# A change to a kernel

A Trainium2 kernel in Tile. Each change is traced through the code before it is run; then its result is given, and at the end why.

## The inputs

From the reference program:

~~~python
D_MODEL = 2048
BATCH = 1
SEQ = 256
DEPTH = 1
N_BRANCH = 4
BRANCH_W = 512
ML_HEADS = 4
ML_DQK = 64
ML_DV = 128
ML_CHUNK = 128
ML_CONV = 3
ATT_WINDOW = (128, 512, 2048)
ATT_DIL = (1, 4, 16)
ATT_NGROUP = 3
ATT_HEADS = 8
ATT_DH = 64
ATT_W = ATT_NGROUP * ATT_HEADS * ATT_DH
SG_CHUNK = 128
SG_GROUPS = 4
SG_DG = BRANCH_W // SG_GROUPS
POOL_WINDOWS = (2, 4, 8, 16)
POOL_DG = BRANCH_W // len(POOL_WINDOWS)
N_EGROUPS = 4
EXP_PER_GROUP = 8
N_EXPERTS = N_EGROUPS * EXP_PER_GROUP
TOP_K = 2
D_EXPERT = 512
MOE_BLOCK = 128
ALPHA = (2.0 * DEPTH) ** 0.25
BETA = (8.0 * DEPTH) ** -0.25
LN_EPS = 1e-5
NEG = -1e30
IN_SIZES = (ML_HEADS * ML_DQK, ML_HEADS * ML_DQK, ML_HEADS * ML_DV, ML_HEADS * ML_DV, 2 * 2 * ML_HEADS,
            ATT_W, ATT_W, ATT_W, BRANCH_W, BRANCH_W, BRANCH_W)
D_IN = sum(IN_SIZES)
IN_SPLITS = tuple(int(c) for c in np.cumsum(IN_SIZES)[:-1])
kernel_name = "hybrid_bidir_mlstm_dilattn_sgmlp_pool_hmoe"
_first_inputs = setup_inputs
~~~

The reference program's inputs, by name, type and shape:

~~~text
x: float32 [1, 256, 2048]
w_in: float32 [1, 2048, 7696]
ml_conv_w: float32 [1, 3, 512]
ml_gate_b: float32 [1, 2, 2, 4]
ml_norm_w: float32 [1, 512]
sg_ln_g: float32 [1, 512]
sg_ln_b: float32 [1, 512]
sg_w: float32 [1, 4, 128, 128]
sg_b: float32 [1, 4, 128]
pool_w: float32 [1, 4, 128, 128]
pool_scale: float32 [1, 512]
w_gate: float32 [1, 2048, 8192]
b_gate: float32 [1, 8192]
w_branch: float32 [1, 4, 512, 2048]
w_out: float32 [1, 2048, 2048]
ln1_g: float32 [1, 2048]
ln1_b: float32 [1, 2048]
w_router_group: float32 [1, 2048, 4]
b_router_group: float32 [1, 4]
w_router_expert: float32 [1, 2048, 32]
b_router_expert: float32 [1, 32]
w_exp_gate: float32 [1, 32, 2048, 512]
w_exp_up: float32 [1, 32, 2048, 512]
w_exp_down: float32 [1, 32, 512, 2048]
ln2_g: float32 [1, 2048]
ln2_b: float32 [1, 2048]
~~~

## The kernel

This version passes the check below. Parts that the changes do not touch are left out, as marked.

~~~python
from contextlib import ExitStack
from itertools import count
import concourse.bass as bass
import concourse.tile as tile
from concourse import mybir
from concourse.bass import ds
from concourse.masks import make_identity
from concourse._compat import with_exitstack
F32 = mybir.dt.float32
F32R = mybir.dt.float32r
I32 = mybir.dt.int32
BF = mybir.dt.bfloat16
AF = mybir.ActivationFunctionType
OP = mybir.AluOpType
AX = mybir.AxisListType.X
PSUM = bass.MemoryType.PSUM
P = 128
T = 256
D = 2048
KT = D // P
NB = 4
NE = 32
CAP = 64
DE = 512
ALPHA = 2.0 ** 0.25
EPS = 1e-5
NEG = -1e30
MQ, MV, MO, AQ, AK, AV, SU, SV, PP = 0, 512, 1024, 1552, 3088, 4624, 6160, 6672, 7184
KC = 2
RAWN, SPLN = 6, 3
IN_ORDER = [MQ, MV, MO, SU, SV, PP] + [c + 512 * g for c in (AV, AK, AQ) for g in range(3)]
MIXERS = 0, 2, 3, 1
RINGS, LATE, RESIDUAL = (5, 8, 3, 1, 1), 8, 3
TURN = (0, 5), (1, 8), (2, 3), (3, 1), (4, 1)
LAST = (0, 512), (512, 512), (1024, 512), (1536, 256), (1792, 256)
EARLY = 25, 40, 3
AHEAD = (0, 6, 12), (0, 6, 12), (0, 8), ()
START = 40
@with_exitstack
def kernel_body(ctx: ExitStack, tc: tile.TileContext, a, out):
    nc = tc.nc
    V, S, G, PE = nc.vector, nc.scalar, nc.gpsimd, nc.tensor
    def pool(name, bufs=1, **kw):
        return ctx.enter_context(tc.tile_pool(name=name, bufs=bufs, **kw))
    loads_in_order = ExitStack()
    loads_in_order.enter_context(tc.manual_schedule(engines={mybir.EngineType.SP}))
    glob = pool("glob")
# ... lines 48 to 50 left out
    splp = dense.enter_context(tc.tile_pool(name="splp", bufs=SPLN))
    rawp = dense.enter_context(tc.tile_pool(name="rawp", bufs=RAWN))
    bigm = dense.enter_context(tc.tile_pool(name="bigm", bufs=1))
    big = bigx.enter_context(tc.tile_pool(name="big", bufs=1))
    pacc = pool("pacc", 2, space=PSUM)
    psm = pool("psm", 4, space=PSUM)
    def big_tile(tag, dt, name):
        return big.tile([P, 4096], dt, tag=tag, name=name)
    def mid_tile(tag, dt, name):
        return bigm.tile([P, 12 * T if tag[-1] == "a" else 4 * T + 8], dt, tag=tag, name=name)
    def sm(name):
        return psm.tile([P, 512], F32, tag="sm", name=name)
    def acc2(name):
        return pacc.tile([P, 1024], F32, tag="acc", name=name)
    bg = []
    def tick():
        while bg:
            try:
                next(bg[0])
                return
            except StopIteration:
                bg.pop(0)
    def drain():
        while bg:
            tick()
    zeros = splp.tile([P, P], mybir.dt.bfloat16, tag="lo", name="zeros")
# ... lines 77 to 81 left out
    xl = big_tile("b2", F32R, "xl").rearrange("p (k t) -> p k t", k=KT)
    def split(hi, lo, src):
        S.activation(hi, src, AF.Copy)
        V.tensor_tensor(lo, src, hi.bitcast(F32), op=OP.subtract)
    def load_x(k0, n):
        r = rawp.tile([P, n, T], F32, tag="raw", name="xraw")
        nc.sync.dma_start(r, a["xT"].rearrange("(p k) t -> p k t", p=P)[:, k0:k0 + n])
        split(xh[:, k0:k0 + n], xl[:, k0:k0 + n], r)
    def load_split(view, k0, c0, xload=False):
        w = 512
        r = rawp.tile([P, KC, w], F32, tag="raw", name="wraw")
        h = splp.tile([P, KC, w], F32R, tag="hi", name="whi")
        l = splp.tile([P, KC, w], F32R, tag="lo", name="wlo")
# ... lines 95 to 100 left out
        if xload and k0 == KT - 2 * KC:
            started.append(G.tensor_copy(glob.tile([1, 1], F32, name="mark"), r[0:1, 0, 0:1]).ins)
# ... lines 103 to 121 left out
    def side_load(dst, src):
        with tc.issue_after(started[0]):
            nc.gpsimd.dma_start(dst, src)
    def next_block():
        while len(ready) < SPLN - 1:
            spec = next(blocks, None)
            if spec is None:
                break
            ready.append(load_split(*spec))
        return ready.pop(0)
    def dense_T(nk, rh, rl):
        ps = acc2("ps_t")
        for k0 in range(0, nk, KC):
# ... lines 135 to 144 left out
        return ps
    def dense_N(nk, rh, rl, between=None, halves=False):
        ps = [acc2("ps_n")]
        if halves:
# ... lines 149 to 174 left out
    ident = glob.tile([P, P], F32, name="ident")
    epsc = glob.tile([P, 1], F32, name="epsc")
    cols = glob.tile([P, 116], F32, name="cols")
# ... lines 178 to 181 left out
    wr = glob.tile([P, KT, 36], F32, tag="wr", name="wr")
    wrs = glob.tile([P, 2, 36], F32, name="wrs")
    g1k = glob.tile([P, KT], F32, name="g1k")
    b1k = glob.tile([P, KT], F32, name="b1k")
    rbias = glob.tile([1, 36], F32, name="rbias")
    def constants():
# ... lines 188 to 190 left out
        rows = rawp.tile([116, P], F32, tag="raw", name="rows")
# ... lines 192 to 201 left out
    def router_constants():
# ... lines 203 to 210 left out
        ones = rawp.tile([P, P], F32, tag="raw", name="ones")
        G.memset(ones, 1.0)
        wtmp = rawp.tile([P, KT, 36], F32, tag="raw", name="wtmp")
# ... lines 214 to 226 left out
    vap = pool_x.enter_context(tc.tile_pool(name="vap", bufs=1, side="right"))
    va = vap.tile([P, 3, 2, 512], F32, name="va")
    mixx = ExitStack()
    mix = mixx.enter_context(tc.tile_pool(name="mix", bufs=1, side="right"))
# ... lines 231 to 238 left out
    def conv_silu():
        for m in range(4):
            V.tensor_scalar(qk[:, m], qkp[:, m, 0:256], convw[:, m:m + 1], None, op0=OP.mult)
            for j in (1, 2):
                V.scalar_tensor_tensor(qk[:, m], qkp[:, m, j:j + 256], convw[:, 4 * j + m:4 * j + m + 1], qk[:, m],
                                       op0=OP.mult, op1=OP.add)
            yield
        S.activation(m5[:, 1032:2056], m5[:, 1032:2056], AF.Silu)
        V.tensor_scalar(m5[:, 1032:1544], m5[:, 1032:1544], 0.125, None, op0=OP.mult)
    NR = 64
    rt_ = lambda n: mix.tile([NR, T], F32, tag=n, name=n)
    gs = mix.tile([16, T], F32, name="gs")
    wgr = mix.tile([P, KT, 16], F32, name="wgr")
    wgs = mix.tile([P, KT, 48], F32R, name="wgs")
# ... lines 253 to 259 left out
        pg = sm("ps_gates")
# ... lines 261 to 267 left out
    acol = mix.tile([P, 2, NR], F32, name="acol")
    fcol = mix.tile([P, 2, NR], F32, name="fcol")
    def mlstm():
        zi, zf = rt_("zi"), rt_("zf")
        gb = mix.tile([NR, 2], F32, name="gb")
# ... lines 273 to 284 left out
        S.activation(e, e, AF.Exp, scale=-1.0)
        V.tensor_scalar(w, e, 1.0, None, op0=OP.add)
        yield
        S.activation(y, w, AF.Ln)
        V.tensor_scalar(w, w, 1.0, None, op0=OP.subtract)
        V.tensor_scalar(den, w, 0.0, None, op0=OP.is_equal)
        V.tensor_tensor(w, w, den, op=OP.add)
        yield
        V.tensor_tensor(y, y, den, op=OP.add)
        V.reciprocal(w, w)
        V.tensor_tensor(y, y, w, op=OP.mult)
        V.tensor_tensor(y, y, e, op=OP.mult)
        yield
        lf = den
        V.scalar_tensor_tensor(lf, zf, 0.0, y, op0=OP.min, op1=OP.subtract)
# ... lines 300 to 304 left out
        on = rt_("e")
        G.memset(on, 1.0)
        bc = rt_("w")
        V.tensor_tensor_scan(bc, on, fl2, 0.0, op0=OP.mult, op1=OP.add)
        aa = zi2
        V.tensor_tensor(aa, zi2, bc, op=OP.subtract)
        yield
        mm = rt_("y")
        V.tensor_tensor_scan(mm, aa, aa, 0.0, op0=OP.max, op1=OP.max)
        flr = rt_("fl2")
        V.tensor_tensor(flr, bc, mm, op=OP.add)
        S.activation(flr, flr, AF.Exp, scale=-1.0)
# ... lines 317 to 322 left out
        nm2 = mix.tile([P, T], F32R, name="nm2")
        twohot = mix.tile([P, NR], F32R, name="twohot")
# ... lines 325 to 333 left out
        stat = mix.tile([P, 8, 6], F32, name="stat")
        mv = mix.tile([P, 8, 2], F32, name="mv")
        sT, pT = {}, {}
        def weights(h, d):
            if d == 0:
# ... lines 339 to 343 left out
                sT[h] = mix.tile([P, 2, T], F32, tag="sT", name="sT", bufs=2)
# ... lines 345 to 348 left out
            for s in range(2):
                lo, hi = (s * P, T) if d == 0 else (0, (s + 1) * P)
                e1 = mix.tile([P, T], F32, tag="e1", name="e1", bufs=4)
# ... lines 352 to 359 left out
        def values(h, d):
# ... lines 361 to 368 left out
            for t in range(2):
                o = psn[:, t * 129:(t + 1) * 129]
                dn = mix.tile([P, 1], F32, tag="dn", name="dn", bufs=4)
# ... lines 372 to 389 left out
        rstd = mix.tile([P, 8], F32, name="rstd")
# ... lines 391 to 397 left out
        for h in range(4):
# ... lines 399 to 402 left out
            yt = mix.tile([P, T], F32, tag="yt", name="yt", bufs=2)
            V.scalar_tensor_tensor(yt, pt[:, :T], mlnw[:, h:h + 1], so[:, h], op0=OP.mult, op1=OP.mult)
            split(yh[:, 0, h], yl[:, 0, h], yt)
    sgw = mix.tile([P, 4, P], F32, name="sgw")
    sgr = {n: mix.tile([P, 512], F32, name=n) for n in ("sg_ln_g", "sg_ln_b", "sg_b")}
    def sg_constants():
        side_load(sgw, a["sg_wT"])
        for n, dst in sgr.items():
            r = rawp.tile([1, 512], F32, tag="raw", name="sgrow")
            side_load(r, a[n].rearrange("(o c) -> o c", o=1))
            G.partition_broadcast(dst, r)
            yield
    def spatial_gating():
        sstat = mix.tile([P, 2, 6], F32, name="sstat")
        smv = mix.tile([P, 2, 2], F32, name="smv")
        srs = mix.tile([P, 2], F32, name="srs")
# ... lines 419 to 429 left out
        for g in range(4):
# ... lines 431 to 433 left out
            yt = mix.tile([P, T], F32, tag="yt", name="yt", bufs=2)
# ... lines 435 to 439 left out
    pw = mix.tile([P, 4, P], F32, name="pw")
    pp = mix.tile([P, 4, 272], F32, name="pp")
    def pooling():
        ti = mix.tile([P, T], F32, name="ti")
        with tc.issue_after(started[0]):
            G.iota(ti, pattern=[[1, T]], base=0, channel_multiplier=0, allow_small_or_imprecise_dtypes=True)
        for g in range(4):
            h = 1 << g
            cnt = mix.tile([P, T], F32, tag="cnt", name="cnt")
            ct = mix.tile([P, T], F32, tag="ct", name="ct")
# ... lines 450 to 455 left out
            while w < 2 * h:
                n -= w
                nx = mix.tile([P, 272], F32, tag="win", name="win", bufs=2)
# ... lines 459 to 461 left out
            dd = mix.tile([P, T], F32, tag="ct", name="dd")
# ... lines 463 to 467 left out
            yt = mix.tile([P, T], F32, tag="yt", name="yt", bufs=2)
# ... lines 469 to 497 left out
    def v_rows(g, vT):
        for s in range(2):
            pt = sm("pt_v")
            for m in range(4):
                PE.transpose(pt[:, m * P:(m + 1) * P], vT[:, m, s * P:(s + 1) * P], ident)
            S.activation(va[:, g, s], pt, AF.Copy)
            yield
    for g in range(3):
        ps = dense_T(KT, xh, xl)
        vT = rawp.tile([P, 4, T], F32, tag="raw", name="vT")
# ... lines 508 to 513 left out
    att = attx.enter_context(tc.tile_pool(name="att", bufs=1, side="right", reuse_waits="tile"))
    jrow = att.tile([P, T], F32, name="jrow")
    nd = att.tile([P, 2, 512], F32, name="nd")
    icol = att.tile([P, 2], F32, name="icol")
    def distances():
# ... lines 519 to 527 left out
        for s in range(2):
            dist = att.tile([P, T], F32, tag="yta", name="dist", bufs=2)
# ... lines 530 to 534 left out
            dint = att.tile([P, P], I32, tag="dint", name="dint", bufs=2)
            V.tensor_copy(dint, dist[:, s * P:(s + 1) * P])
            for g, msk in ((1, 3), (2, 15)):
                o = nd[:, s, T + P * (g - 1):T + P * g]
                dm = att.tile([P, P], I32, tag="dint", name="dm", bufs=2)
                V.tensor_scalar(dm, dint, msk, None, op0=OP.bitwise_and)
                dmf = att.tile([P, P], F32, tag="sc", name="dmf", bufs=2)
# ... lines 542 to 548 left out
    qa, ka = (bigm.tile([P, 12, T], F32, tag=tag, name=nm) for tag, nm in (("m5a", "qa"), ("m6a", "ka")))
    q2 = [bigm.tile([P, 3, T], F32R, tag=tag, name="q2") for tag in ("m5b", "m6b")]
    k2 = att.tile([P, 2, 3, 2, T], F32R, name="k2")
# ... lines 552 to 561 left out
    def attention():
        sc, pT = {}, {}
        def parts(hp):
            S.activation(q2[0], qa[:, hp:12:4], AF.Copy)
            G.tensor_tensor(q2[1], qa[:, hp:12:4], q2[0].bitcast(F32), op=OP.subtract)
            for j in range(2):
                pr = slice(64 * j, 64 * j + 64)
                S.activation(k2[pr, 0, :, j], ka[pr, hp:12:4], AF.Copy)
                G.tensor_tensor(k2[pr, 1, :, j], ka[pr, hp:12:4], k2[pr, 0, :, j].bitcast(F32), op=OP.subtract)
        def scores(hp, s):
# ... lines 572 to 581 left out
            for j in range(2):
                slope = 2.0 ** (-(2 * hp + j + 1) / 3.0)
                t = att.tile([P, 512], F32, tag="sc", name="sc", bufs=2)
# ... lines 585 to 588 left out
                st = att.tile([P, 4], F32, tag="st", name="st", bufs=4)
# ... lines 590 to 594 left out
        def turn(hp, s, j):
            if s == 0:
                pT[hp, j] = att.tile([P, 2, 512], F32, tag="pT", name="pT", bufs=3)
            ptp = sm("pt_p")
            for b in range(4):
                PE.transpose(ptp[:, b * P:(b + 1) * P], sc[hp, s, j][:, b * P:(b + 1) * P], ident)
            S.activation(pT[hp, j][:, s], ptp, AF.Copy)
        def outputs(hp):
# ... lines 603 to 613 left out
            yt = att.tile([P, T], F32, tag="yta", name="yta", bufs=2)
# ... lines 615 to 632 left out
    rings, x1p, xk_p, ys_p, xe_p, hs_p, ex_p = [], [], [], [], [], [], []
    w1v = a["w_exp_gate"].rearrange("e (p k) f -> e p (k f)", p=P)
    w3v = a["w_exp_up"].rearrange("e (p k) f -> e p (k f)", p=P)
    w2v = a["w_exp_down"].rearrange("e (p k) c -> e p k c", p=P)
# ... lines 637 to 650 left out
    loads = list(expert_loads())
    loaded = {}
    used = [0]
    def places():
        turn = [i for i in TURN for i in [i[0]] * i[1]]
        slot = lambda i: rings[i].tile([P, 2048], F32, tag="er", name="er")
        for i in turn:
            yield slot(i)
        yield ys_p[0].tile([P, 2048], F32, tag="ys", name="er_ys")
        for s in range(2):
            yield x1p[0].tile([P, D], F32, tag=f"x1{s}", name="er_x1")
        while True:
            for i in turn:
                yield slot(i)
    place = places()
    issued = count()
    def prefetch():
        i, t = next(issued), next(place)
        src = loads[i]
        nc.sync.dma_start(t if len(src.shape) == 2 else t[:, :src.shape[1] * src.shape[2]].rearrange("p (k c) -> p k c", k=src.shape[1]), src)
        loaded[i] = t
    def eload():
        while used[0] not in loaded:
            prefetch()
        used[0] += 1
        return loaded.pop(used[0] - 1)
    def early():
        for i in range(EARLY[1]):
            if i >= EARLY[0] and (i - EARLY[0]) % EARLY[2] == 0:
                prefetch()
            yield
    def quarters(t):
        return [t[:, q * 4 * T:(q + 1) * 4 * T].rearrange("p (k t) -> p k t", k=4) for q in range(t.shape[1] // (4 * T))]
    bg.append(attention())
    gat = att
    for db in range(4):
        mer = gat.tile([P, 4 * T], F32, tag="mer", name="mer")
        for i, n in enumerate(MIXERS):
            ps = dense_T(KT, xh, xl)
            sig = gat.tile([P, 4 * T], F32, tag="sig", name="sig")
# ... lines 691 to 705 left out
        if db == 0:
            attx.close()
            pool_x.close()
            rings.append(pool("ring_e", RINGS[0], side="right", reuse_waits="tile"))
            gatx = ExitStack()
            gat = gatx.enter_context(tc.tile_pool(name="gat", bufs=1, side="right", reuse_waits="tile"))
# ... lines 712 to 715 left out
    bigx.close()
    x1p.append(pool("x1p", side="right", reuse_waits="tile"))
    rings.append(pool("ring_a", RINGS[1], side="right", reuse_waits="tile"))
    x1 = [x1p[0].tile([P, D], F32, tag=f"x1{s}", name="x1") for s in range(2)]
    def bcast_row(dst, src, row):
        nc.gpsimd.dma_start(row, src.rearrange("(o c) -> o c", o=1))
        G.partition_broadcast(dst, row)
    stat = glob.tile([P, 2, 5, 6], F32, name="lstat")
    def ln_stats(s):
        mv = glob.tile([P, 2], F32, tag="lmv", name="lmv", bufs=2)
        rs = glob.tile([P, 2], F32, tag="lrs", name="lrs", bufs=2)
        V.bn_aggr(mv, stat[:, s, 0:4])
        S.activation(rs[:, 0:1], mv[:, 1:2], AF.Sqrt, bias=epsc)
        V.reciprocal(rs[:, 0:1], rs[:, 0:1])
        V.scalar_tensor_tensor(rs[:, 1:2], mv[:, 0:1], -1.0, rs[:, 0:1], op0=OP.mult, op1=OP.mult)
        return mv, rs
    wrp = ExitStack()
    wrt = wrp.enter_context(tc.tile_pool(name="wrt", bufs=1))
    wr2 = wrt.tile([P, 12, 72], F32R, name="wr2")
    split(wr2[:, :, 0:36], wr2[:, :, 36:72], wr[:, 0:12])
    stack = glob.tile([72, 36], F32, name="stack")
    V.tensor_tensor(stack, ident[0:72, 0:36], ident[0:72, 36:72], op=OP.add)
    pl, pl2 = sm("ps_lg"), sm("ps_lg2")
    last = [None]
    def router_products(c):
        yield
        for j in range(0, 4, 2):
# ... lines 743 to 747 left out
            xt = rawp.tile([P, 2, 2, T], F32R, tag="raw", name="x1T")
# ... lines 749 to 755 left out
        if c == 2:
            S.activation(glob.tile([P, 1], F32, tag="warm", name="warm"), stat[:, 0, 2, 1:2], AF.Sqrt, bias=epsc, scale=0.0)
            lgt = rawp.tile([72, T], F32, tag="raw", name="lgt")
# ... lines 759 to 763 left out
    def last_router_products(s):
        pt = sm("pt_x1")
        for i in range(4):
            PE.transpose(pt[:, i * P:(i + 1) * P], x1[s][:, (12 + i) * P:(13 + i) * P], ident)
        xt = splp.tile([P, 512], F32, tag="lo", name="x1T")
        S.activation(xt, pt, AF.Copy)
        for i in range(4):
            last[0] = PE.matmul(pl[:, 36 * s:36 * s + 36], xt[:, i * P:(i + 1) * P], wr[:, 12 + i],
                                start=False, stop=(i == 3), skip_group_check=True)
    for c in range(4):
        cc = slice(512 * c, 512 * (c + 1))
# ... lines 775 to 787 left out
    dense.close()
    xe_p.append(pool("xep", reuse_waits="tile"))
    ys_p.append(pool("ysp", reuse_waits="tile"))
    rings.append(pool("ring_b", RINGS[2], reuse_waits="tile"))
    xk_p.append(pool("xkp", reuse_waits="tile"))
    hs_p.append(pool("hsp", reuse_waits="tile"))
    for i, n in enumerate(RINGS[3:]):
        rings.append(pool(f"ring_c{i}", n, reuse_waits="tile"))
    rt = pool("rt", 1, reuse_waits="tile")
    ex_p.append(pool("ex", 1, reuse_waits="tile"))
    iv = rt.tile([P, NE], F32, name="iv")
    i64 = rt.tile([P, CAP], F32, name="i64")
    onesb = rt.tile([P, P], BF, name="onesb")
    upper = rt.tile([P, P], BF, name="upper")
# ... lines 802 to 805 left out
    lg = rt.tile([P, 2, 36], F32, name="lg")
    for s in range(2):
        V.scalar_tensor_tensor(lg[:, s], pl[:, s * 36:(s + 1) * 36], rss[s][:, 0:1], wrs[:, 1], op0=OP.mult, op1=OP.add)
    xk = xk_p[0].tile([P, 2, KT, P], F32, name="xk")
# ... lines 810 to 813 left out
    r1 = lambda n: rt.tile([P, 2, 1], F32, name=n)
    def first_max(src, n, nm):
        mx, ix = r1("mx" + nm), r1("ix" + nm)
        eq = rt.tile([P, 2, n], F32, name="eq" + nm)
        V.tensor_reduce(mx, src, axis=AX, op=OP.max)
        for s in range(2):
            V.scalar_tensor_tensor(eq[:, s], src[:, s], mx[:, s], iv[:, :n], op0=OP.is_equal, op1=OP.mult)
        V.tensor_reduce(ix, eq, axis=AX, op=OP.min)
        return mx, ix
    wrf = wr.rearrange("p k c -> p (k c)")
# ... lines 824 to 826 left out
    products_in_order = ExitStack()
    products_in_order.enter_context(tc.manual_schedule(engines={mybir.EngineType.PE}))
    def keep_clock(t, n=1):
        n_ = t.shape[1] * t.shape[2]
        for i in range(n):
            PE.matmul(junk[0:n_], t.rearrange("p s e -> p (s e)"), wrf[:, 0:512], start=True, stop=True)
    keep_clock(lg, 2)
    gmx, gix = first_max(lg[:, :, 0:4], 4, "g")
    gneg = rt.tile([P, 2, 4], F32, name="gneg")
    for s in range(2):
        V.tensor_scalar(gneg[:, s], iv[:, :4], gix[:, s], NEG, op0=OP.not_equal, op1=OP.mult)
    le = rt.tile([P, 2, NE], F32, name="le")
# ... lines 839 to 842 left out
    oh1 = rt.tile([P, 2, NE], F32, name="oh1")
    V.tensor_tensor(oh1, iv[:, None, :].to_broadcast([P, 2, NE]), ix1.to_broadcast([P, 2, NE]), op=OP.is_equal)
    keep_clock(oh1)
    le2 = rt.tile([P, 2, NE], F32, name="le2")
# ... lines 847 to 849 left out
    asg = rt.tile([P, 2, NE], BF, name="asg")
# ... lines 851 to 856 left out
    pos = rt.tile([P, 2, NE], F32, name="pos")
    V.scalar_tensor_tensor(pos.rearrange("p s e -> p (s e)"), pp_[:, 0:64], 1.0, asg.rearrange("p s e -> p (s e)"),
                           op0=OP.add, op1=OP.mult)
    wts = rt.tile([P, 2, NE], F32, name="wts")
    cnt = rt.tile([1, NE + 1], I32, name="cnt")
    def route_weights():
        pe4 = rt.tile([P, 2, 4], F32, name="pe4")
# ... lines 864 to 866 left out
        V.tensor_reduce(psel, pe4, axis=AX, op=OP.add)
        V.reciprocal(psel, psel)
        ex, w1s, w2s = r1("ex"), r1("w1s"), r1("w2s")
        V.tensor_tensor(ex, mx2, mx1, op=OP.subtract)
        S.activation(ex, ex, AF.Exp)
        V.tensor_scalar(w1s, ex, 1.0, None, op0=OP.add)
        V.reciprocal(w1s, w1s)
        V.tensor_tensor(w2s, ex, w1s, op=OP.mult)
        V.tensor_tensor(w1s, w1s, psel, op=OP.mult)
        V.tensor_tensor(w2s, w2s, psel, op=OP.mult)
# ... lines 877 to 880 left out
        for s in range(2):
            PE.matmul(pc[:, 0:NE], onesb, asg[:, s], start=(s == 0), stop=(s == 1))
        V.tensor_copy(cnt[:, 0:NE], pc[0:1, 0:NE])
        V.tensor_reduce(cnt[:, NE:NE + 1], pc[0:1, 0:NE], axis=AX, op=OP.max)
    rows2, quarter = [], ex_p[0].tile([24, 4], F32, name="quarter")
    def load_rows():
        r = next(place)
        rows, hi = r[0:24, 0:512], r[0:24, 512:1024]
        for i in range(6):
            nc.gpsimd.dma_start(rows.rearrange("(c i) x -> i c x", i=6)[i],
                                a["ln2_b" if i % 2 else "ln2_g"].rearrange("(m c) -> m c", c=512))
        for j, k in enumerate(("ln1_g", "ln1_b")):
            nc.gpsimd.dma_start(r[24 + 4 * j:28 + 4 * j, 0:512], a[k].rearrange("(m c) -> m c", c=512))
        six = ident[0:24, 0:24].rearrange("p (c i) -> p c i", i=6)
        V.tensor_reduce(quarter, six, axis=AX, op=OP.add)
        sel = ex_p[0].tile([24, 1], F32, name="sel")
        V.tensor_reduce(sel, six[:, :, 2:4], axis=mybir.AxisListType.XY, op=OP.add)
        V.tensor_scalar(sel, sel, -1.0, None, op0=OP.mult)
        S.activation(hi.bitcast(F32R), rows, AF.Copy)
        rows2.append(glob.tile([24, 512], F32R, tag="wr", name="rows2"))
        V.scalar_tensor_tensor(rows2[0], hi, sel, rows, op0=OP.mult, op1=OP.add)
        return r[0:32, 0:512]
    def row(rows, i):
        pg = sm("ps_ln")
        n = rows.shape[0]
        PE.matmul(pg, ident[:n, i:i + 1].to_broadcast([n, P]), rows, start=True, stop=True)
        return pg
    g2 = []
    def ln2_scale():
        pgs = []
        for c in range(4):
            pgs.append(row(g2[0][0:4, 0:512], c))
            yield
        for c in range(4):
            S.activation(g2[0][:, 512 * c:512 * (c + 1)], pgs[c], AF.Copy)
        yield
    def residual(rows):
        for c in range(4):
            cc = slice(512 * c, 512 * (c + 1))
            pg = row(rows, 24 + c)
            for s in range(2):
                pr = sm("ps_r")
                V.scalar_tensor_tensor(pr.rearrange("p (q k) -> p q k", k=KT),
                                       xk[:, s, :, 32 * c:32 * (c + 1)].rearrange("p k q -> p q k"), ALPHA,
                                       pg.rearrange("p (q k) -> p q k", k=KT), op0=OP.mult, op1=OP.mult)
                V.tensor_tensor(acc[s][:, cc], acc[s][:, cc], pr, op=OP.add)
            yield
            pg = row(rows, 28 + c)
            for s in range(2):
                V.scalar_tensor_tensor(acc[s][:, cc], pg, ALPHA, acc[s][:, cc], op0=OP.mult, op1=OP.add)
            yield
    def affine(i, o, src, k):
        if i % 2:
            return S.activation(o, src, AF.Identity, bias=b1k[:, k:k + 1], scale=g1k[:, k:k + 1])
        return V.tensor_scalar(o, src, g1k[:, k:k + 1], b1k[:, k:k + 1], op0=OP.mult, op1=OP.add)
    def late_block(e, b):
        pcol = ex_p[0].tile([P, 2, 2], F32, tag="pcol", name="pcol")
        V.tensor_scalar(pcol[:, 0, :, None], pos[:, :, ds(e, 1)], float(b * CAP), None, op0=OP.subtract)
        V.tensor_copy(pcol[:, 1, :, None], wts[:, :, ds(e, 1)])
        hst = hs_p[0].tile([P, 2, DE], F32, tag="hs", name="hs_l")
        oh, ow = (hst[:, 1, o:o + 2 * CAP].rearrange("p (s c) -> p s c", s=2) for o in (4 * CAP, 6 * CAP))
        for s in range(2):
            V.tensor_scalar(oh[:, s], i64, pcol[:, 0, s:s + 1], None, op0=OP.is_equal)
            V.tensor_scalar(ow[:, s], oh[:, s], pcol[:, 1, s:s + 1], None, op0=OP.mult)
        xe = rings[2].tile([P, KT, CAP], F32, tag="er", name="xe_l")
        for k in range(0, KT, 8):
            pd = sm("ps_dl")
            for j in range(8):
                for s in range(2):
                    PE.matmul(pd[:, j * CAP:(j + 1) * CAP], xk[:, s, k + j], oh[:, s], start=(s == 0), stop=(s == 1))
            for j in range(8):
                affine(k // 8, xe[:, k + j], pd[:, j * CAP:(j + 1) * CAP], k + j)
        gu = acc2("gu_l")
        for wv, o0 in ((w1v, 0), (w3v, 512)):
            for k0 in range(0, KT, 2):
                wt = rings[2].tile([P, 1024], F32, tag="er", name="er_l")
                nc.scalar.dma_start(wt, wv[ds(e, 1), :, k0 * DE:(k0 + 2) * DE].rearrange("e p f -> (e p) f"))
                for k in range(2):
                    PE.matmul(gu[:CAP, o0:o0 + 512], xe[:, k0 + k], wt[:, k * DE:(k + 1) * DE],
                              start=(k0 + k == 0), stop=(k0 + k == KT - 1))
        hs = hst[:, 0]
        S.activation(hs[:CAP], gu[:CAP, 0:512], AF.Silu)
        V.tensor_tensor(hs[:CAP], hs[:CAP], gu[:CAP, 512:1024], op=OP.mult)
        hsk = hs[:CAP].rearrange("p (f k) -> p k f", k=4)
        pt = sm("pt_l")
        for k in range(4):
            PE.transpose(pt[:, k * CAP:(k + 1) * CAP], hsk[:, k], ident[:CAP, :CAP])
        hT = hst[:, 1, :4 * CAP].rearrange("p (k c) -> p k c", k=4)
        V.tensor_copy(hT.rearrange("p k c -> p (k c)"), pt[:, :4 * CAP])
        pt = sm("pt_l2")
        for s in range(2):
            PE.transpose(pt[:CAP, s * P:(s + 1) * P], ow[:, s], ident)
        cb = ex_p[0].tile([P, 2 * P], F32, tag="cb", name="cb_l")
        V.tensor_copy(cb[:CAP], pt[:CAP, :2 * P])
        for hf in range(2):
            py = acc2("py_l")
            for k in range(4):
                wt = rings[2].tile([P, 1024], F32, tag="er", name="er_l")
                nc.scalar.dma_start(wt, w2v[ds(e, 1), :, k, hf * 1024:(hf + 1) * 1024].rearrange("e p c -> (e p) c"))
                for c in range(2):
                    PE.matmul(py[:CAP, c * 512:(c + 1) * 512], hT[:, k], wt[:, c * 512:(c + 1) * 512],
                              start=(k == 0), stop=(k == 3))
            ys = rings[2].tile([P, 1024], F32, tag="er", name="ys_l")
            V.tensor_copy(ys[:CAP], py[:CAP])
            for s in range(2):
                for c in range(2):
                    pc = sm("ps_cl")
                    PE.matmul(pc, cb[:CAP, s * P:(s + 1) * P], ys[:CAP, c * 512:(c + 1) * 512], start=True, stop=True)
                    o = acc[s][:, hf * 1024 + c * 512:hf * 1024 + (c + 1) * 512]
                    V.tensor_tensor(o, o, pc, op=OP.add)
    def dispatch(p):
        oh = ex_p[0].tile([P, 2, 2, CAP], F32, tag="oh", name="oh", bufs=2)
        eg = slice(2 * p, 2 * p + 2)
        V.tensor_tensor(oh, i64[:, None, None, :].to_broadcast([P, 2, 2, CAP]),
                        pos[:, :, eg, None].to_broadcast([P, 2, 2, CAP]), op=OP.is_equal)
        xe = xe_p[0].tile([P, KT, 2, CAP], F32, tag="xe", name="xe")
        return xe, oh
    lastxe = [None, None]
    def dispatch_part(p, k):
        xe, oh = keep[p]
        pd = sm("ps_d")
        for j in range(4):
            for s in range(2):
                PE.matmul(pd[:, j * P:(j + 1) * P], xk[:, s, k + j], oh[:, s].rearrange("p e c -> p (e c)"),
                          start=(s == 0), stop=(s == 1))
        for j in range(4):
            lastxe[k // 4 % 2] = affine(k // 4, xe[:, k + j].rearrange("p e c -> p (e c)"), pd[:, j * P:(j + 1) * P], k + j)
    def gate_up(p, beside):
        gu = acc2("gu")
        for i, o0 in enumerate((0, 512)):
            for k0 in range(0, KT, 2):
                for f in beside.get(8 * i + k0 // 2, ()):
                    f()
                xe = keep[p][0]
                if k0 % 4 == 0:
                    wt = [eload() for j in range(2)]
                for k in range(k0, k0 + 2):
                    for j in range(2):
                        PE.matmul(gu[64 * j:64 * j + 64, o0:o0 + 512], xe[:, k, j],
                                  wt[j][:, k % 4 * DE:(k % 4 + 1) * DE], start=(k == 0), stop=(k == KT - 1))
        hst = hs_p[0].tile([P, 2, DE], F32, tag="hs", name="hs")
        hs = hst[:, 0]
        S.activation(hs, gu[:, 0:512], AF.Silu)
        V.tensor_tensor(hs, hs, gu[:, 512:1024], op=OP.mult)
        return hst
    def turn_hidden(hst):
        hT = hst[:, 1].rearrange("p (k c) -> p k c", k=4)
        hsk = hst[:, 0].rearrange("p (f k) -> p k f", k=4)
        pt = sm("pt_hs")
        for k in range(4):
            PE.transpose(pt[:, k * P:(k + 1) * P], hsk[:, k], ident)
        S.activation(hT.rearrange("p k c -> p (k c)"), pt, AF.Copy)
        return hT
    def turn_places(p):
# ... lines 1035 to 1042 left out
        cb = ex_p[0].tile([P, 2 * P], F32R, tag="cb", name="cb")
        V.tensor_copy(cb, pt[:, :2 * P])
        ws = ex_p[0].tile([P, 1], F32, tag="ws", name="ws", bufs=2)
        for j in range(2):
            V.tensor_copy(ws[64 * j:64 * j + 64], pt[64 * j:64 * j + 64, 2 * P + j:2 * P + j + 1])
        return cb, ws
    def weighed(src, ws, t):
        yh, yl = t[:, 0, 0:src.shape[1]], t[:, 1, 0:src.shape[1]]
        S.activation(yh, src, AF.Copy, scale=ws)
        V.scalar_tensor_tensor(yl, src, ws, yh.bitcast(F32), op0=OP.mult, op1=OP.subtract)
        return yh, yl
    def scale_last(c, w):
        for s in range(2):
            o = acc[s][:, c:c + w]
            V.tensor_tensor(o, o, g2[0][:, c:c + w], op=OP.mult)
    def combine(c, ys, cb, w=512, first=False, last=False):
        pcs = []
        for s in range(2):
            pcs.append(sm("ps_c")[:, 0:w])
            for i in range(2):
                PE.matmul(pcs[s], cb[:, s * P:(s + 1) * P], ys[i], start=(i == 0), stop=(i == 1))
        for s in range(2):
            o = acc[s][:, c:c + w]
            if first:
                V.tensor_copy(o, pcs[s])
            else:
                V.tensor_tensor(o, o, pcs[s], op=OP.add)
            if last:
                V.bn_stats(stat[:, s, LAST.index((c, w))], o)
        if last and (c, w) != LAST[-1]:
            scale_last(c, w)
    def down(hT):
        py = [acc2("py") for hf in range(2)]
        for k in range(4):
            wt = [eload() for j in range(2)]
            for c in range(4):
                for j in range(2):
                    PE.matmul(py[c // 2][64 * j:64 * j + 64, c % 2 * 512:(c % 2 + 1) * 512], hT[:, k, 64 * j:64 * j + 64],
                              wt[j][:, c * 512:(c + 1) * 512], start=(k == 0), stop=(k == 3))
        return [py[c // 2][:, c % 2 * 512:(c % 2 + 1) * 512] for c in range(4)]
    def down_last(hT, cb, ws):
        before = None
        for i, (c, w) in enumerate(LAST):
            py = acc2("py")
            wt = [eload() for j in range(2)]
            for k in range(4):
                for j in range(2):
                    PE.matmul(py[64 * j:64 * j + 64, 0:w], hT[:, k, 64 * j:64 * j + 64],
                              wt[j][:, k * w:(k + 1) * w], start=(k == 0), stop=(k == 3))
            if before is not None:
                combine(*before, last=True)
            before = c, weighed(py[:, 0:w], ws, ys[:, i % 2]), cb, w
        combine(*before, last=True)
    NP = NE // 2
    keep = {}
    keep[0] = dispatch(0)
    pending = []
    def later(f):
        def g():
            with tc.issue_after(lastxe[0].ins), tc.issue_after(lastxe[1].ins):
                f()
        return g
    def finish():
        combine(*pending.pop(0))
    def late_places():
        while pending:
            finish()
        with tc.If(most > CAP):
            with tc.For_i(0, NE) as e:
                n = nc.values_load(cnt[0:1, ds(e, 1)], min_val=0, max_val=T)
                for b in range(1, T // CAP):
                    with tc.If(n > b * CAP):
                        late_block(e, b)
    acc = ys = None
    for p in range(NP):
        if p == LATE:
            most = nc.values_load(cnt[0:1, NE:NE + 1], min_val=0, max_val=T)
        last = p == NP - 1
        if p == LATE + 2:
            late_places()
        beside = {i: [finish] for i in range(1, 1 + len(pending))} if p else {i: [lambda k=k: dispatch_part(0, k) for k in ks]
                                                       for i, ks in ((0, (0, 4)), (2, (8,)), (4, (12,)))}
        if p == 0:
            beside[6] = [later(route_weights)]
        if p == RESIDUAL:
            res = residual(load_rows())
            beside |= {i: [lambda: next(res)] for i in range(4, 12)}
        if p == NP - 2:
            g2.append(next(place))
            nc.gpsimd.dma_start(g2[0][0:4, 0:512], a["ln2_g"].rearrange("(m c) -> m c", c=512))
            scale2 = ln2_scale()
            beside |= {i: [lambda: next(scale2)] for i in range(4, 9)}
        hst = gate_up(p, beside)
        if last:
            S.activation(glob.tile([P, 1], F32, tag="warm", name="warm2"), hst[:, 0, 0:1], AF.Sqrt, bias=epsc, scale=0.0)
            cb, ws = turn_places(p)
            junk = sm("junk2")
            xef = keep[p][0].rearrange("p k e c -> p (k e c)")
# ... lines 1141 to 1148 left out
        cb, ws = turn_places(p)
        dispatch_part(p + 1, 8)
        py = down(hT)
        if p == 0:
            ys = ys_p[0].tile([P, 2, 2, 512], F32R, tag="ys", name="ys")
            acc = [x1p[0].tile([P, D], F32, tag=f"x1{s}", name="acc") for s in range(2)]
# ... lines 1155 to 1160 left out
    lmv = ex_p[0].tile([P, 2, 2], F32, name="lmv")
    lrs = ex_p[0].tile([P, 2], F32, name="lrs")
    lnb = ex_p[0].tile([P, 2], F32, name="lnb")
    col = ex_p[0].tile([P, 2, 4, 6], F32R, name="col")
    G.memset(col.bitcast(F32), 1.0)
    G.memset(col[:, :, :, 5].bitcast(F32), 0.0)
    ctx.enter_context(tc.manual_schedule(engines={mybir.EngineType.DVE, mybir.EngineType.SP}))
    for s in range(2):
        V.bn_aggr(lmv[:, s], stat[:, s])
    S.activation(lrs, lmv[:, :, 1], AF.Sqrt, bias=epsc)
    scale_last(*LAST[-1])
    V.reciprocal(lrs, lrs)
    V.scalar_tensor_tensor(lnb, lmv[:, :, 0], -1.0, lrs, op0=OP.mult, op1=OP.mult)
    for i in (0, 2):
        V.tensor_copy(col[:, :, :, i], lnb[:, :, None].to_broadcast([P, 2, 4]))
    V.tensor_tensor(col[:, :, :, 4], lnb[:, :, None].to_broadcast([P, 2, 4]), col[:, :, :, 0].bitcast(F32), op=OP.subtract)
    pt = sm("pt_col")
    for s in range(2):
        PE.transpose(pt[:24, s * P:(s + 1) * P], col[:, s].rearrange("p c i -> p (c i)").bitcast(F32), ident)
    lhs = hs_p[0].tile([24, 4, 2 * P], F32R, tag="hs", name="lhs")
# ... lines 1181 to 1185 left out
    for i in range(8):
        c, s = divmod(i, 2)
        cc = slice(512 * c, 512 * (c + 1))
        pg = sm("ps_b")
        PE.matmul(pg, lhs[:, c, s * P:(s + 1) * P], rows2[0], start=True, stop=True)
        o = acc[s][:, cc]
        V.scalar_tensor_tensor(o, o, lrs[:, s:s + 1], pg, op0=OP.mult, op1=OP.add)
        nc.sync.dma_start(out[s * P:(s + 1) * P, cc], o)
_SAME = ["w_in", "ml_conv_w", "ml_gate_b", "ml_norm_w", "sg_ln_g", "sg_ln_b", "sg_b", "pool_w", "pool_scale", "w_gate",
         "b_gate", "w_branch", "w_out", "ln1_g", "ln1_b", "w_router_group", "b_router_group", "w_router_expert",
         "b_router_expert", "w_exp_gate", "w_exp_up", "w_exp_down", "ln2_g", "ln2_b"]
def _layout(inputs):
    import numpy as _np
    arr = {n: _np.asarray(inputs[n])[0] for n in _SAME}
    arr["sg_b"] = arr["sg_b"].reshape(-1)
    x = _np.asarray(inputs["x"])[0]
    arr["x"] = x
    arr["xT"] = x.T
    arr["sg_wT"] = _np.asarray(inputs["sg_w"])[0].transpose(2, 0, 1)
    return {n: _np.ascontiguousarray(v) for n, v in arr.items()}
def kernel(**inputs):
# ... lines 1207 to 1213 left out
    for name, v in _layout(inputs).items():
        arrays[f"in_{name}_dram"] = v
        args[name] = nc.dram_tensor(f"in_{name}_dram", v.shape, _mybir.dt.from_np(v.dtype), kind="ExternalInput").ap()
    out = nc.dram_tensor("out_0_dram", (T, D), F32, kind="ExternalOutput").ap()
# ... lines 1218 to 1222 left out
~~~

## The check

Each version is built for the chip and then run in the instruction-level simulator with its race detector on. The run must end, and the outputs must be finite and agree with the reference within bounds. A version can fail by a data race, a semaphore race, a deadlock, NaN or inf, wrong values, a read of memory that it has not written, or a refusal by the build. The simulator fills memory that was never written with NaN and refuses most reads of bytes that still belong to an earlier tile. Tile gives a tile its slot at its first write; tiles of one tag take their slots in the order in which the code first writes them, while other ready work may be reordered; a deadlock over slots is found when the kernel is built.

## Change 1, to the kernel above

~~~diff
--- before.py
+++ after.py
@@ -179,7 +179,7 @@
     mlnw = cols[:, 64:68]
     plsc = cols[:, 68:72]
     convw = cols[:, 72:84]
-    wr = glob.tile([P, KT, 36], F32, tag="wr", name="wr")
+    wr = glob.tile([P, KT, 36], F32, name="wr")
     wrs = glob.tile([P, 2, 36], F32, name="wrs")
     g1k = glob.tile([P, KT], F32, name="g1k")
     b1k = glob.tile([P, KT], F32, name="b1k")
@@ -882,42 +882,49 @@
             PE.matmul(pc[:, 0:NE], onesb, asg[:, s], start=(s == 0), stop=(s == 1))
         V.tensor_copy(cnt[:, 0:NE], pc[0:1, 0:NE])
         V.tensor_reduce(cnt[:, NE:NE + 1], pc[0:1, 0:NE], axis=AX, op=OP.max)
-    rows2, quarter = [], ex_p[0].tile([24, 4], F32, name="quarter")
-    def load_rows():
-        r = next(place)
-        rows, hi = r[0:24, 0:512], r[0:24, 512:1024]
-        for i in range(6):
-            nc.gpsimd.dma_start(rows.rearrange("(c i) x -> i c x", i=6)[i],
-                                a["ln2_b" if i % 2 else "ln2_g"].rearrange("(m c) -> m c", c=512))
-        for j, k in enumerate(("ln1_g", "ln1_b")):
-            nc.gpsimd.dma_start(r[24 + 4 * j:28 + 4 * j, 0:512], a[k].rearrange("(m c) -> m c", c=512))
+    lnrow = wrf[0:36, 0:512]
+    rows2 = wrf[0:24, 0:512]
+    for i in range(6):
+        nc.gpsimd.dma_start(rows2.rearrange("(c i) x -> i c x", i=6)[i],
+                            a["ln2_b" if i % 2 else "ln2_g"].rearrange("(m c) -> m c", c=512))
+    for j, k in enumerate(("ln1_g", "ln1_b", "ln2_g")):
+        nc.gpsimd.dma_start(lnrow[24 + 4 * j:28 + 4 * j], a[k].rearrange("(m c) -> m c", c=512))
+    quarter = ex_p[0].tile([24, 4], F32, name="quarter")
+    sel = ex_p[0].tile([24, 1], F32, name="sel")
+    def ln_row(r):
+        pg = sm("ps_ln")
+        PE.matmul(pg, ident[:36, 24 + r:25 + r].to_broadcast([36, P]), lnrow, start=True, stop=True)
+        return pg
+    g2, rr, og = [], [], []
+    def ln2_rows():
+        pgs = []
+        for c in range(4):
+            pgs.append(ln_row(8 + c))
+            yield
+        while len(loads) - 1 not in loaded:
+            prefetch()
+        g2.append(next(place))
+        rr.append(next(place)[0:24].bitcast(F32R))
+        og.extend([next(place), next(place)])
+        for c in range(4):
+            S.activation(g2[0][:, 512 * c:512 * (c + 1)], pgs[c], AF.Copy)
         six = ident[0:24, 0:24].rearrange("p (c i) -> p c i", i=6)
         V.tensor_reduce(quarter, six, axis=AX, op=OP.add)
-        sel = ex_p[0].tile([24, 1], F32, name="sel")
         V.tensor_reduce(sel, six[:, :, 2:4], axis=mybir.AxisListType.XY, op=OP.add)
         V.tensor_scalar(sel, sel, -1.0, None, op0=OP.mult)
-        S.activation(hi.bitcast(F32R), rows, AF.Copy)
-        rows2.append(glob.tile([24, 512], F32R, tag="wr", name="rows2"))
-        V.scalar_tensor_tensor(rows2[0], hi, sel, rows, op0=OP.mult, op1=OP.add)
-        return r[0:32, 0:512]
-    def row(rows, i):
-        pg = sm("ps_ln")
-        n = rows.shape[0]
-        PE.matmul(pg, ident[:n, i:i + 1].to_broadcast([n, P]), rows, start=True, stop=True)
-        return pg
-    g2 = []
-    def ln2_scale():
-        pgs = []
-        for c in range(4):
-            pgs.append(row(g2[0][0:4, 0:512], c))
-            yield
-        for c in range(4):
-            S.activation(g2[0][:, 512 * c:512 * (c + 1)], pgs[c], AF.Copy)
-        yield
-    def residual(rows):
+        S.activation(rr[0][:, 512:1024], rows2, AF.Copy)
+        V.scalar_tensor_tensor(rr[0][:, 0:512], rr[0][:, 512:1024].bitcast(F32), sel, rows2, op0=OP.mult, op1=OP.add)
+        yield
+    def scaled(c, w, stats=False):
+        for s in range(2):
+            o = acc[s][:, c:c + w]
+            if stats:
+                V.bn_stats(stat[:, s, LAST.index((c, w))], o)
+            V.tensor_tensor(og[s][:, c:c + w], o, g2[0][:, c:c + w], op=OP.mult)
+    def residual():
         for c in range(4):
             cc = slice(512 * c, 512 * (c + 1))
-            pg = row(rows, 24 + c)
+            pg = ln_row(c)
             for s in range(2):
                 pr = sm("ps_r")
                 V.scalar_tensor_tensor(pr.rearrange("p (q k) -> p q k", k=KT),
@@ -925,7 +932,7 @@
                                        pg.rearrange("p (q k) -> p q k", k=KT), op0=OP.mult, op1=OP.mult)
                 V.tensor_tensor(acc[s][:, cc], acc[s][:, cc], pr, op=OP.add)
             yield
-            pg = row(rows, 28 + c)
+            pg = ln_row(4 + c)
             for s in range(2):
                 V.scalar_tensor_tensor(acc[s][:, cc], pg, ALPHA, acc[s][:, cc], op0=OP.mult, op1=OP.add)
             yield
@@ -954,7 +961,7 @@
         for wv, o0 in ((w1v, 0), (w3v, 512)):
             for k0 in range(0, KT, 2):
                 wt = rings[2].tile([P, 1024], F32, tag="er", name="er_l")
-                nc.scalar.dma_start(wt, wv[ds(e, 1), :, k0 * DE:(k0 + 2) * DE].rearrange("e p f -> (e p) f"))
+                nc.sync.dma_start(wt, wv[ds(e, 1), :, k0 * DE:(k0 + 2) * DE].rearrange("e p f -> (e p) f"))
                 for k in range(2):
                     PE.matmul(gu[:CAP, o0:o0 + 512], xe[:, k0 + k], wt[:, k * DE:(k + 1) * DE],
                               start=(k0 + k == 0), stop=(k0 + k == KT - 1))
@@ -970,13 +977,13 @@
         pt = sm("pt_l2")
         for s in range(2):
             PE.transpose(pt[:CAP, s * P:(s + 1) * P], ow[:, s], ident)
-        cb = ex_p[0].tile([P, 2 * P], F32, tag="cb", name="cb_l")
+        cb = rings[0].tile([P, 2 * P], F32, tag="er", name="cb_l")
         V.tensor_copy(cb[:CAP], pt[:CAP, :2 * P])
         for hf in range(2):
             py = acc2("py_l")
             for k in range(4):
                 wt = rings[2].tile([P, 1024], F32, tag="er", name="er_l")
-                nc.scalar.dma_start(wt, w2v[ds(e, 1), :, k, hf * 1024:(hf + 1) * 1024].rearrange("e p c -> (e p) c"))
+                nc.sync.dma_start(wt, w2v[ds(e, 1), :, k, hf * 1024:(hf + 1) * 1024].rearrange("e p c -> (e p) c"))
                 for c in range(2):
                     PE.matmul(py[:CAP, c * 512:(c + 1) * 512], hT[:, k], wt[:, c * 512:(c + 1) * 512],
                               start=(k == 0), stop=(k == 3))
@@ -1051,10 +1058,6 @@
         S.activation(yh, src, AF.Copy, scale=ws)
         V.scalar_tensor_tensor(yl, src, ws, yh.bitcast(F32), op0=OP.mult, op1=OP.subtract)
         return yh, yl
-    def scale_last(c, w):
-        for s in range(2):
-            o = acc[s][:, c:c + w]
-            V.tensor_tensor(o, o, g2[0][:, c:c + w], op=OP.mult)
     def combine(c, ys, cb, w=512, first=False, last=False):
         pcs = []
         for s in range(2):
@@ -1070,7 +1073,7 @@
             if last:
                 V.bn_stats(stat[:, s, LAST.index((c, w))], o)
         if last and (c, w) != LAST[-1]:
-            scale_last(c, w)
+            scaled(c, w)
     def down(hT):
         py = [acc2("py") for hf in range(2)]
         for k in range(4):
@@ -1080,7 +1083,17 @@
                     PE.matmul(py[c // 2][64 * j:64 * j + 64, c % 2 * 512:(c % 2 + 1) * 512], hT[:, k, 64 * j:64 * j + 64],
                               wt[j][:, c * 512:(c + 1) * 512], start=(k == 0), stop=(k == 3))
         return [py[c // 2][:, c % 2 * 512:(c % 2 + 1) * 512] for c in range(4)]
+    def late_places():
+        with tc.If(most > CAP):
+            with tc.For_i(0, NE) as e:
+                n = nc.values_load(cnt[0:1, ds(e, 1)], min_val=0, max_val=T)
+                for b in range(1, T // CAP):
+                    with tc.If(n > b * CAP):
+                        late_block(e, b)
+            for c, w in LAST[:-2]:
+                scaled(c, w, True)
     def down_last(hT, cb, ws):
+        products_in_order.enter_context(tc.manual_schedule(engines={mybir.EngineType.DVE}))
         before = None
         for i, (c, w) in enumerate(LAST):
             py = acc2("py")
@@ -1089,9 +1102,12 @@
                 for j in range(2):
                     PE.matmul(py[64 * j:64 * j + 64, 0:w], hT[:, k, 64 * j:64 * j + 64],
                               wt[j][:, k * w:(k + 1) * w], start=(k == 0), stop=(k == 3))
+            y = weighed(py[:, 0:w], ws, ys[:, i % 2])
+            if i == len(LAST) - 1:
+                late_places()
             if before is not None:
                 combine(*before, last=True)
-            before = c, weighed(py[:, 0:w], ws, ys[:, i % 2]), cb, w
+            before = c, y, cb, w
         combine(*before, last=True)
     NP = NE // 2
     keep = {}
@@ -1104,34 +1120,21 @@
         return g
     def finish():
         combine(*pending.pop(0))
-    def late_places():
-        while pending:
-            finish()
-        with tc.If(most > CAP):
-            with tc.For_i(0, NE) as e:
-                n = nc.values_load(cnt[0:1, ds(e, 1)], min_val=0, max_val=T)
-                for b in range(1, T // CAP):
-                    with tc.If(n > b * CAP):
-                        late_block(e, b)
     acc = ys = None
     for p in range(NP):
         if p == LATE:
             most = nc.values_load(cnt[0:1, NE:NE + 1], min_val=0, max_val=T)
         last = p == NP - 1
-        if p == LATE + 2:
-            late_places()
         beside = {i: [finish] for i in range(1, 1 + len(pending))} if p else {i: [lambda k=k: dispatch_part(0, k) for k in ks]
                                                        for i, ks in ((0, (0, 4)), (2, (8,)), (4, (12,)))}
         if p == 0:
             beside[6] = [later(route_weights)]
         if p == RESIDUAL:
-            res = residual(load_rows())
+            res = residual()
             beside |= {i: [lambda: next(res)] for i in range(4, 12)}
-        if p == NP - 2:
-            g2.append(next(place))
-            nc.gpsimd.dma_start(g2[0][0:4, 0:512], a["ln2_g"].rearrange("(m c) -> m c", c=512))
-            scale2 = ln2_scale()
-            beside |= {i: [lambda: next(scale2)] for i in range(4, 9)}
+        if last:
+            rows = ln2_rows()
+            beside |= {i: [lambda: next(rows)] for i in (4, 5, 6, 7, 10)}
         hst = gate_up(p, beside)
         if last:
             S.activation(glob.tile([P, 1], F32, tag="warm", name="warm2"), hst[:, 0, 0:1], AF.Sqrt, bias=epsc, scale=0.0)
@@ -1164,11 +1167,11 @@
     col = ex_p[0].tile([P, 2, 4, 6], F32R, name="col")
     G.memset(col.bitcast(F32), 1.0)
     G.memset(col[:, :, :, 5].bitcast(F32), 0.0)
-    ctx.enter_context(tc.manual_schedule(engines={mybir.EngineType.DVE, mybir.EngineType.SP}))
+    ctx.enter_context(tc.manual_schedule(engines={mybir.EngineType.SP}))
     for s in range(2):
         V.bn_aggr(lmv[:, s], stat[:, s])
     S.activation(lrs, lmv[:, :, 1], AF.Sqrt, bias=epsc)
-    scale_last(*LAST[-1])
+    scaled(*LAST[-1])
     V.reciprocal(lrs, lrs)
     V.scalar_tensor_tensor(lnb, lmv[:, :, 0], -1.0, lrs, op0=OP.mult, op1=OP.mult)
     for i in (0, 2):
@@ -1187,8 +1190,8 @@
         c, s = divmod(i, 2)
         cc = slice(512 * c, 512 * (c + 1))
         pg = sm("ps_b")
-        PE.matmul(pg, lhs[:, c, s * P:(s + 1) * P], rows2[0], start=True, stop=True)
-        o = acc[s][:, cc]
+        PE.matmul(pg, lhs[:, c, s * P:(s + 1) * P], rr[0][:, 0:512], start=True, stop=True)
+        o = og[s][:, cc]
         V.scalar_tensor_tensor(o, o, lrs[:, s:s + 1], pg, op0=OP.mult, op1=OP.add)
         nc.sync.dma_start(out[s * P:(s + 1) * P, cc], o)
 _SAME = ["w_in", "ml_conv_w", "ml_gate_b", "ml_norm_w", "sg_ln_g", "sg_ln_b", "sg_b", "pool_w", "pool_scale", "w_gate",
~~~

### Trace

1. The hunks in order, as bookkeeping.
 - `wr` loses `tag="wr"`. It stays a glob tile [128, 16, 36] F32, 2304 bytes per partition.
 - `load_rows`, `row` and `ln2_scale` go. The views `lnrow = wrf[0:36, 0:512]` and `rows2 = wrf[0:24, 0:512]` arrive with nine gpsimd DMAs into them. `ln_row`, `ln2_rows` and `scaled` are new, and `g2`, `rr`, `og` come from `place`.
 - `residual` uses `ln_row(c)` and `ln_row(4 + c)`.
 - `late_block`: weight DMAs move from scalar to sync, and `cb_l` moves from `ex_p` to `rings[0]`.
 - `scale_last` goes, and `combine` calls `scaled`.
 - `late_places` moves into `down_last` at i = 4, with a rescale, and no longer drains `pending`. DVE becomes manually ordered inside `down_last`.
 - The p loop calls `ln2_rows` at steps 4, 5, 6, 7, 10 of the last pair.
 - The tail keeps only SP in its `manual_schedule`, reads `rr[0][:, 0:512]`, and uses `og` in place of `acc`.

2. The rows written into `wr`. `wrf` is [128, 576], so 36 x 512 fits. The six strided DMAs put `ln2_g` (i even) and `ln2_b` (i odd), chunk c, at row 6c+i. The loop over j fills rows 24-27, 28-31 and 32-35 with `ln1_g`, `ln1_b` and `ln2_g`. That covers 0..35 completely. `ident[:36, 24 + r:25 + r]` selects row 24+r: r = c gives ln1_g, 4+c gives ln1_b, 8+c gives ln2_g (row 32+c). All correct. The destination steps partitions in dim 0 only, the form the Trainium skill's DMA page requires.

3. Is `wr` still wanted when it is overwritten? Its printed value readers are `split(wr2...)` and the `wr[:, 12 + i]` matmuls in `last_router_products`; the products end up in `pl`, and `lg` has read `pl` before these DMAs in the code. `keep_clock` reads `wrf[:, 0:512]` only into `junk`. Any later such read sees finite data, since every partition of `wr` was loaded. The same tile carries both uses, so Tile tracks write-after-read from PE to the DMA. Lines 824-826 and 851-856 are left out, but they precede the DMAs in the code. No stale or unordered access shows.

4. How many places are consumed? Each pair uses 16 loads in `gate_up` (2 x 4 x 2) and 8 in `down`; the last uses 16 + 10. That is 15 x 24 + 26 = 386, so loads 0..385. `expert_loads` is left out; this count rests on `eload` calls. With `load_rows` gone, no printed line takes a place before `ln2_rows`, so `g2` = 386, `rr` = 387, `og` = 388, 389.

5. Which ring do these fall in? Positions 0-17 are one turn, 18-20 are ys and x1, then turns of 18. (386 - 21) mod 18 = 5. Turn indices 5..12 are ring 1, so all four tiles lie in ring 1. `late_block` uses rings 2 and 0. Ring 2 holds positions 376-378, read at i = 0 and 1 of `down_last`; ring 0 holds 381-385, the last read at i = 4. All those matmuls precede `late_places`, so neither `xe_l` plus `wt` nor `cb_l` waits on a held tile.

6. Can the forced prefetch at step 10 wait on a later read? At step 10, i = 1 and k0 = 4, and the callbacks run before that step's `eload`. Loads used: 360 + 8 + 2 = 370. The prefetch runs through 385, whose slot was held by 367, already read. `g2` takes the slot of 368 and `rr` that of 369, both read at steps 8 and 9. Ring 1 then has 370..375 plus two, which is eight of eight. `og` needs 370 and 371, read at steps 10-11, while `og` is first written in `down_last`. The order of first writes agrees with the code, so no cycle.

7. PSUM slots: four `ps_ln` tiles live from steps 4-7 to step 10, the whole `sm` tag of 4. Does anything ask for `sm` in between? For the last pair only `finish` can. `ys` has two halves and `weighed` overwrites one per column, so a correct passing version cannot leave more than two columns uncombined. The filling lines 1155-1160 are left out, but that bounds `pending` to steps 1 and 2. Steps 4..7 then do not overwrite a `finish` entry, and no `finish` asks for `sm` in between. Five calls meet five yields, so `next(rows)` never raises.

8. Dropping the drain in `late_places`: at p = 10 pending now goes through `beside` as at other pairs. No combine is lost with pending at most 2.

9. `rr`: ACT writes `rr[:, 512:1024]` as F32R from `rows2`, then VectorE writes `rr[:, 0:512]` = hi * sel + rows, with sel = -1 for i in {2, 3}. Both writers have F32R outputs, the old formula, and columns 0..511 are what the final matmul reads. `quarter` and `sel` are written here, before the tail. `g2[0]` gets all 2048 columns from the PSUM copies.

10. Late timing in `down_last`. At i = 4: matmuls, `weighed` into `ys[:, 0]`, `late_places`, combine of chunk 3 from `ys[:, 1]`, then chunk 4. `ys[:, 0]` was last read by combine of chunk 2 at i = 3, so no overwrite. Chunks 0-2 already have statistics and `og`. If the branch runs, `for c, w in LAST[:-2]: scaled(c, w, True)` redoes exactly these three from the changed `acc`. `acc` itself is no longer scaled in place, so the redo is valid. Chunks 3 and 4 get statistics afterwards.

11. Live tiles across the branch. The last pair's `cb` is still needed, and `cb_l` no longer takes that single slot. `hs` (one slot) holds `hT`, whose last read is the i = 4 matmul, just before. Both `py` tiles have been read by `weighed`. `pos`, `wts`, `cnt`, `xk` are in open pools. The sync DMAs come after every expert load has been issued, so the SP order holds nothing up.

12. The DVE order inside `down_last` follows code order, and steps 5-11 show every dependency pointing back in the code. Where `products_in_order` closes is left out; nested scheduling contexts are already used for SP and PE. The tail's order without its own DVE entry still has Tile's dependencies.

13. The tail: `scaled(*LAST[-1])` fills columns 1792-2047, chunk 3 filled 1536-1791, and earlier combines filled 0-1535, so every `og` byte is written before `V.scalar_tensor_tensor(o, o, ...)`. Matmul operands are F32R [24, 128] and [24, 512]. Legal and complete. Glob shows no growth.

14. No fault was found. The riskiest new access is the late block's use of rings 0 and 2 beside four long-lived ring tiles; the count 386 placing them at turn index 5, ring 1, closes it. Remaining doubt lies in the left-out scheduling close and pending lines. The forecast is a pass.

Verdict before the run: it passes the check (chance of passing: 82 in 100).

### Result

The version passed the check.

## Why change 1 passed

A near version deadlocked:

~~~text
DeadlockException: Deadlock detected!
Tile xe_l_14917 (needed by I-14881, BassTileConditionalBlock from kernel.py::1087) is waiting for a slot of tag 'er' of pool 'ring_a' (bufs=8); only 4 of that tag's slots are held (by er_14731, er_14732, er_14733, er_14734), but this control-flow block can't start until as many are free as its body uses.
If the tiles on a line above must be live at the same time, raise bufs= for their tag or give some of them another tag.
  line 1221, in kernel: with _tile.TileContext(nc, schedule_with_timeline_sim=True) as tc:
~~~

From that version to this one:

~~~diff
--- before.py
+++ after.py
@@ -950,5 +950,5 @@
             V.tensor_scalar(oh[:, s], i64, pcol[:, 0, s:s + 1], None, op0=OP.is_equal)
             V.tensor_scalar(ow[:, s], oh[:, s], pcol[:, 1, s:s + 1], None, op0=OP.mult)
-        xe = rings[1].tile([P, KT, CAP], F32, tag="er", name="xe_l")
+        xe = rings[2].tile([P, KT, CAP], F32, tag="er", name="xe_l")
         for k in range(0, KT, 8):
             pd = sm("ps_dl")
@@ -961,5 +961,5 @@
         for wv, o0 in ((w1v, 0), (w3v, 512)):
             for k0 in range(0, KT, 2):
-                wt = rings[1].tile([P, 1024], F32, tag="er", name="er_l")
+                wt = rings[2].tile([P, 1024], F32, tag="er", name="er_l")
                 nc.sync.dma_start(wt, wv[ds(e, 1), :, k0 * DE:(k0 + 2) * DE].rearrange("e p f -> (e p) f"))
                 for k in range(2):
@@ -983,10 +983,10 @@
             py = acc2("py_l")
             for k in range(4):
-                wt = rings[1].tile([P, 1024], F32, tag="er", name="er_l")
+                wt = rings[2].tile([P, 1024], F32, tag="er", name="er_l")
                 nc.sync.dma_start(wt, w2v[ds(e, 1), :, k, hf * 1024:(hf + 1) * 1024].rearrange("e p c -> (e p) c"))
                 for c in range(2):
                     PE.matmul(py[:CAP, c * 512:(c + 1) * 512], hT[:, k], wt[:, c * 512:(c + 1) * 512],
                               start=(k == 0), stop=(k == 3))
-            ys = rings[1].tile([P, 1024], F32, tag="er", name="ys_l")
+            ys = rings[2].tile([P, 1024], F32, tag="er", name="ys_l")
             V.tensor_copy(ys[:CAP], py[:CAP])
             for s in range(2):
@@ -1094,5 +1094,5 @@
                 scaled(c, w, True)
     def down_last(hT, cb, ws):
-        pass
+        products_in_order.enter_context(tc.manual_schedule(engines={mybir.EngineType.DVE}))
         before = None
         for i, (c, w) in enumerate(LAST):
@@ -1103,7 +1103,7 @@
                     PE.matmul(py[64 * j:64 * j + 64, 0:w], hT[:, k, 64 * j:64 * j + 64],
                               wt[j][:, k * w:(k + 1) * w], start=(k == 0), stop=(k == 3))
+            y = weighed(py[:, 0:w], ws, ys[:, i % 2])
             if i == len(LAST) - 1:
                 late_places()
-            y = weighed(py[:, 0:w], ws, ys[:, i % 2])
             if before is not None:
                 combine(*before, last=True)
~~~

The easiest place to break is `late_places()` inside `down_last`, because four ring tiles must outlive it: `g2`, `rr` and the two `og` tiles. Loads end at 385, so these take places 386 to 389. After the first 21 places a turn is 18 long, and (386 - 21) mod 18 = 5, which puts all four in `ring_a`.

`xe = rings[2].tile(...)` and its neighbours `wt` and `ys` keep the branch out of that ring. Ring 2 last holds loads 376 to 378, read at i = 0 and 1 of `down_last`, so its three slots can be free when the branch starts.

The near version took `xe_l`, both `er_l` tiles and `ys_l` from `rings[1]`. The message reports `ring_a` (bufs=8) with four slots held, er_14731 to er_14734, and gives the deciding rule: the control-flow block "can't start until as many are free as its body uses". The four held are very likely `g2`, `rr` and `og`, since the count and ring match; the message does not name them so. They are read after the branch, in `scaled` and the tail, so they cannot be freed first. The old kernel also used `rings[2]`, and ran `late_places` at `LATE + 2`, before `g2` was taken.

On a chip. No chip run of this version is shown, and a pass in the simulator leaves that open.

The trace in hindsight. Step 5 decided it: 386 places, turn index 5, four tiles in ring 1, and rings 2 and 0 released by the `down_last` matmuls. Step 14 named the same access. The trace did not state that a block reserves its body's slots as a whole; the near message supplies that. The pass bears out, for the simulator, that no combine was lost or blocked, as steps 7 and 8 forecast, and that the unseen close of `products_in_order` in step 12 does no harm; the bound of two on `pending` still rests on left-out lines 1155-1160 and the two halves of `ys`. Step 4's count rested on `eload` calls, with `expert_loads` unseen.

To carry over. When a conditional block is moved past the point where long-lived tiles take slots of a rotating tag, compute which ring those tiles fall in, and check that the tags from which its body takes new tiles have as many free slots as those tiles use before it starts.
